# fp16 hi/lo split operands for the layer-modulation column sums and for the PEER sub-key scores, in place of fp32 matmuls

A Trainium2 kernel in Tile, reviewed for correctness before it was run.

## The reference

~~~python
import jax, jax.numpy as jnp
from jax import lax
import numpy as np
D_MODEL = 1024
BATCH = 1
SEQ = 256
DEPTH = 2
MIX_WIDTH = D_MODEL
POOL_WIDTH = MIX_WIDTH // 2
POOL_WINDOWS = (2, 4, 8, 16)
N_POOL_GROUPS = len(POOL_WINDOWS)
POOL_GROUP = POOL_WIDTH // N_POOL_GROUPS
ATTN_WIDTH = MIX_WIDTH - POOL_WIDTH
HEAD_DIM = 64
N_HEADS = ATTN_WIDTH // HEAD_DIM
N_KV_HEADS = 2
GQA_GROUP = N_HEADS // N_KV_HEADS
WINDOW = 128
BLOCK = 128
Q_OFF = POOL_WIDTH
K_OFF = Q_OFF + N_HEADS * HEAD_DIM
V_OFF = K_OFF + N_KV_HEADS * HEAD_DIM
IN_WIDTH = V_OFF + N_KV_HEADS * HEAD_DIM
N_KEYS = 128
N_EXPERTS = N_KEYS * N_KEYS
PEER_HEADS = 8
PEER_TOPK = 16
D_KEY = 256
D_HALF = D_KEY // 2
PEER_CHUNK = 128
RMS_EPS = 1e-6
N_MOD = 6
kernel_name = "hybrid_pool_swa_peer_adaln_trunk"
def rms_norm(x, g):
    xf = x.astype(jnp.float32)
    y = xf * lax.rsqrt(jnp.mean(xf * xf, axis=-1, keepdims=True) + RMS_EPS)
    return (y * g.astype(jnp.float32)).astype(x.dtype)
def alibi_slopes(n_heads):
    return jnp.exp2(-8.0 * jnp.arange(1, n_heads + 1, dtype=jnp.float32) / n_heads)
def multiscale_pool(p, pool_w, pool_scale):
    B, S, _ = p.shape
    pg = p.reshape(B, S, N_POOL_GROUPS, POOL_GROUP)
    cs = jnp.cumsum(pg.astype(jnp.float32), axis=1)
    pos1 = jnp.arange(1, S + 1, dtype=jnp.float32)
    means = []
    for g, w in enumerate(POOL_WINDOWS):
        cg = cs[:, :, g]
        lag = jnp.pad(cg, ((0, 0), (w, 0), (0, 0)))[:, :S]
        means.append((cg - lag) / jnp.minimum(pos1, float(w))[None, :, None])
    pooled = jnp.stack(means, axis=2).astype(p.dtype) - pg
    mixed = jnp.einsum('bsgc,gcd->bsgd', pooled, pool_w)
    return mixed.reshape(B, S, POOL_WIDTH) * pool_scale
def band_blocks(t, nb):
    B = t.shape[0]
    tb = t.reshape(B, nb, BLOCK, N_KV_HEADS, HEAD_DIM)
    prev = jnp.pad(tb, ((0, 0), (1, 0), (0, 0), (0, 0), (0, 0)))[:, :nb]
    return jnp.concatenate([prev, tb], axis=2)
def sliding_window_attention(q, k, v, sinks):
    B, S = q.shape[:2]
    nb = S // BLOCK
    qb = q.reshape(B, nb, BLOCK, N_KV_HEADS, GQA_GROUP, HEAD_DIM)
    kb = band_blocks(k, nb)
    vb = band_blocks(v, nb)
    scores = jnp.einsum('bnqkgd,bnskd->bnkgqs', qb, kb,
                        preferred_element_type=jnp.float32) * (HEAD_DIM ** -0.5)
    qi = jnp.arange(BLOCK)[:, None]
    sj = jnp.arange(2 * BLOCK)[None, :]
    dist = qi + BLOCK - sj
    band_ok = (dist >= 0) & (dist < WINDOW)
    blk = jnp.arange(nb)[:, None, None]
    valid = band_ok[None] & ((blk > 0) | (sj[None] >= BLOCK))
    slopes = alibi_slopes(N_HEADS).reshape(N_KV_HEADS, GQA_GROUP)
    bias = -slopes[:, :, None, None] * dist.astype(jnp.float32)
    scores = jnp.where(valid[None, :, None, None], scores + bias[None, None], -jnp.inf)
    sink = sinks.astype(jnp.float32).reshape(N_KV_HEADS, GQA_GROUP)[None, None, :, :, None, None]
    sink = jnp.broadcast_to(sink, scores.shape[:-1] + (1,))
    probs = jax.nn.softmax(jnp.concatenate([scores, sink], axis=-1), axis=-1)[..., :-1]
    out = jnp.einsum('bnkgqs,bnskd->bnqkgd', probs.astype(v.dtype), vb)
    return out.reshape(B, S, N_HEADS * HEAD_DIM)
def peer_ffn(h, wq, subkeys, u, v):
    B, S, D = h.shape
    T = B * S
    hf = h.reshape(T, D)
    q = (hf @ wq).reshape(T, PEER_HEADS, 2, D_HALF)
    s = jnp.einsum('thpd,pnd->thpn', q, subkeys, preferred_element_type=jnp.float32)
    top_s, top_i = lax.top_k(s, PEER_TOPK)
    cand = top_s[:, :, 0, :, None] + top_s[:, :, 1, None, :]
    best_s, best_j = lax.top_k(cand.reshape(T, PEER_HEADS, PEER_TOPK * PEER_TOPK), PEER_TOPK)
    i1 = jnp.take_along_axis(top_i[:, :, 0], best_j // PEER_TOPK, axis=-1)
    i2 = jnp.take_along_axis(top_i[:, :, 1], best_j % PEER_TOPK, axis=-1)
    expert = (i1 * N_KEYS + i2).reshape(T, PEER_HEADS * PEER_TOPK)
    gate = jax.nn.softmax(best_s, axis=-1).reshape(T, PEER_HEADS * PEER_TOPK).astype(h.dtype)
    nc = T // PEER_CHUNK
    def expert_block(args):
        hc, ec, gc = args
        uc = jnp.take(u, ec, axis=0)
        a = jnp.einsum('cd,ced->ce', hc, uc)
        act = jax.nn.gelu(a, approximate=False) * gc
        vc = jnp.take(v, ec, axis=0)
        return jnp.einsum('ce,ced->cd', act, vc)
    out = lax.map(expert_block, (hf.reshape(nc, PEER_CHUNK, D),
                                 expert.reshape(nc, PEER_CHUNK, -1),
                                 gate.reshape(nc, PEER_CHUNK, -1)))
    return out.reshape(B, S, D)
def setup_inputs(seed: int = 0) -> dict:
    key = jax.random.key(seed)
    ks = jax.random.split(key, 20)
    f32 = jnp.float32
    nrm = lambda k, shape, s: jax.random.normal(k, shape, f32) * s
    return {
        "x": nrm(ks[0], (BATCH, SEQ, D_MODEL), 1.0),
        "c": nrm(ks[1], (BATCH, D_MODEL), 1.0),
        "w_ada": nrm(ks[2], (DEPTH, D_MODEL, N_MOD * D_MODEL), 0.5 * D_MODEL ** -0.5),
        "b_ada": nrm(ks[3], (DEPTH, N_MOD * D_MODEL), 0.02),
        "norm1_g": 1.0 + nrm(ks[4], (DEPTH, D_MODEL), 0.05),
        "norm2_g": 1.0 + nrm(ks[5], (DEPTH, D_MODEL), 0.05),
        "w_in": nrm(ks[6], (DEPTH, D_MODEL, IN_WIDTH), D_MODEL ** -0.5),
        "pool_w": nrm(ks[7], (DEPTH, N_POOL_GROUPS, POOL_GROUP, POOL_GROUP), POOL_GROUP ** -0.5),
        "pool_scale": 1.0 + nrm(ks[8], (DEPTH, POOL_WIDTH), 0.1),
        "q_norm_g": 1.0 + nrm(ks[9], (DEPTH, HEAD_DIM), 0.05),
        "k_norm_g": 1.0 + nrm(ks[10], (DEPTH, HEAD_DIM), 0.05),
        "attn_sinks": nrm(ks[11], (DEPTH, N_HEADS), 0.5),
        "mix_norm_g": 1.0 + nrm(ks[12], (DEPTH, MIX_WIDTH), 0.05),
        "w_out": nrm(ks[13], (DEPTH, MIX_WIDTH, D_MODEL), MIX_WIDTH ** -0.5),
        "peer_wq": nrm(ks[14], (DEPTH, D_MODEL, PEER_HEADS * D_KEY), D_MODEL ** -0.5),
        "peer_subkeys": nrm(ks[15], (DEPTH, 2, N_KEYS, D_HALF), D_HALF ** -0.5),
        "peer_u": nrm(ks[16], (DEPTH, N_EXPERTS, D_MODEL), D_MODEL ** -0.5),
        "peer_v": nrm(ks[17], (DEPTH, N_EXPERTS, D_MODEL), PEER_HEADS ** -0.5),
    }
def reference(x, c, w_ada, b_ada, norm1_g, norm2_g, w_in, pool_w, pool_scale, q_norm_g,
              k_norm_g, attn_sinks, mix_norm_g, w_out, peer_wq, peer_subkeys, peer_u, peer_v):
    B, S, D = x.shape
    cond = jax.nn.silu(c)
    for l in range(DEPTH):
        mod = (cond @ w_ada[l] + b_ada[l])[:, None, :]
        sh1, sc1, g1, sh2, sc2, g2 = jnp.split(mod, N_MOD, axis=-1)
        h = rms_norm(x, norm1_g[l]) * (1.0 + sc1) + sh1
        proj = h @ w_in[l]
        p = proj[..., :Q_OFF]
        q = proj[..., Q_OFF:K_OFF].reshape(B, S, N_HEADS, HEAD_DIM)
        k = proj[..., K_OFF:V_OFF].reshape(B, S, N_KV_HEADS, HEAD_DIM)
        v = proj[..., V_OFF:].reshape(B, S, N_KV_HEADS, HEAD_DIM)
        q = rms_norm(q, q_norm_g[l])
        k = rms_norm(k, k_norm_g[l])
        pool_out = multiscale_pool(p, pool_w[l], pool_scale[l])
        attn_out = sliding_window_attention(q, k, v, attn_sinks[l])
        y = jnp.concatenate([pool_out, attn_out], axis=-1).reshape(B, S, 2, MIX_WIDTH // 2)
        y = rms_norm(y, jnp.ones((MIX_WIDTH // 2,), jnp.float32)).reshape(B, S, MIX_WIDTH) * mix_norm_g[l]
        x = x + g1 * (y @ w_out[l])
        h2 = rms_norm(x, norm2_g[l]) * (1.0 + sc2) + sh2
        x = x + g2 * peer_ffn(h2, peer_wq[l], peer_subkeys[l], peer_u[l], peer_v[l])
    return x
_drawn_inputs = setup_inputs
def setup_inputs(seed=0):
    import zlib
    import numpy as np
    out = dict(_drawn_inputs(seed))
    spreads = {}
    factors = {'norm2_g': 3.08, 'q_norm_g': 5.081, 'k_norm_g': 5.027, 'attn_sinks': 8.0}
    for name, (base, spread) in spreads.items():
        noise = np.random.default_rng([zlib.crc32(name.encode()), seed]).standard_normal(out[name].shape)
        drawn = base * np.exp(spread * noise) if base else spread * noise
        out[name] = __import__('jax').numpy.asarray(drawn.astype(out[name].dtype))
    for name, factor in factors.items():
        out[name] = (out[name] * factor).astype(out[name].dtype)
    return out
~~~

## The kernel before

This version passed the check below.

Parts that the change does not touch are left out, as marked.

~~~python
from contextlib import ExitStack
import concourse.bass as bass
import concourse.tile as tile
from concourse import mybir
from concourse._compat import with_exitstack
F32 = mybir.dt.float32
F16 = mybir.dt.float16
I32 = mybir.dt.int32
U16 = mybir.dt.uint16
AF = mybir.ActivationFunctionType
ALU = mybir.AluOpType
AX = mybir.AxisListType
L = 2
D = 1024
T = 256
P = 128
H = 8
EPS = 1e-6
WS = 256.0
VS = 16.0
GS = 16.0
NEG = -3.0e38
NTAIL = 5
NPOOL = 0
NSC = 5
SMALL = 25
NQ = 5
XAT = 3
TAT = 10
NCOL = 74
_INS = ["x", "cc", "adar", "win", "wout", "wq", "u", "v", "cols", "brow", "pw", "psc",
        "snk", "skt", "msk", "band", "cst", "iota", "ident16"]
class Arena:
    def __init__(self, ap, lo, hi):
        self.ap, self.at, self.hi = ap, lo, hi
    def f(self, n, dt=F32):
        w = n if dt in (F32, I32) else (n + 1) // 2
        w = (w + 7) // 8 * 8
        assert self.at + w <= self.hi, (self.at, w, self.hi)
        r = self.ap[:, self.at:self.at + w]
        self.at += w
# ... lines 42 to 44 left out
class Stream:
# ... lines 46 to 52 left out
    def _dma(self, upto):
        while self.nd <= min(upto, len(self.items) - 1):
            if self.items[self.nd][3:]:
                t = self.hl.tile([P, 2048], F16, name="hlt", tag="hl").bitcast(F32)
            else:
                t = self.raw.tile([P, 1024], F32, name="rawt", tag="raw")
            self.dma_ins.append(self.nc.sync.dma_start(t, self.items[self.nd][0]).ins)
            self.rt[self.nd] = t
            self.nd += 1
    def split(self, r, scale, hi, lo):
        self.hi_ins = self.nc.scalar.activation(hi, r, AF.Copy, scale=scale).ins
        self.lo_ins = self.nc.vector.scalar_tensor_tensor(lo, in0=r, scalar=scale, in1=hi, op0=ALU.mult,
                                                          op1=ALU.subtract).ins
    def _conv(self, upto):
        while self.ncv <= min(upto, self.limit, len(self.items) - 1):
            i = self.ncv
            self._dma(i)
            scale = self.items[i][1]
            if scale is not None:
                t = self.hl.tile([P, 2048], F16, name="hlt", tag="hl")
                hi, lo = t[:, :1024], t[:, 1024:]
                self.split(self.rt.pop(i), scale, hi, lo)
                self.ct[i] = (hi, lo)
            self.ncv += 1
    def get(self, kind):
# ... lines 78 to 81 left out
        self.at += 1
        return self.ct.pop(i) if self.items[i][1] is not None else self.rt.pop(i)
    def advance(self, ahead=None):
        self.limit = len(self.items)
        self._conv(self.at + (self.ac if ahead is None else ahead))
    def kind(self):
        return self.items[self.at][2] if self.at < len(self.items) else None
@with_exitstack
def trunk(ctx, tc, ins, out):
    nc = tc.nc
    act_e, dve, pe = nc.scalar, nc.vector, nc.tensor
    const = ctx.enter_context(tc.tile_pool(name="const", bufs=1))
    raw = ctx.enter_context(tc.tile_pool(name="raw", bufs=5))
    hl = ctx.enter_context(tc.tile_pool(name="hl", bufs=5))
    oh = ctx.enter_context(tc.tile_pool(name="oh", bufs=2))
    small = ctx.enter_context(tc.tile_pool(name="small", bufs=2))
    ps = ctx.enter_context(tc.tile_pool(name="ps", bufs=2, space=bass.MemoryType.PSUM))
    def pmm():
        return ps.tile([P, 512], F32, name="mm", tag="mm", bufs=2)
    def pacc():
        return ps.tile([P, 512], F32, name="acc", tag="acc", bufs=4)
    def pg():
        return ps.tile([P, 512], F32, name="g", tag="g", bufs=2)
    act = const.tile([P, P * T], F32, name="act")
    act3 = act.rearrange("p (i t) -> p i t", t=T)
    HALF = P * T // 2
    PRE = 10 * 1024
    FREE = PRE + 2560
    junk = act[:, PRE + 2048:PRE + 2304].bitcast(F16)
    x_sb = const.tile([P, 2, D], F32, name="x_sb")
    hbuf = const.tile([P, 2, 8, T], F16, name="hbuf")
    hhi, hlo = hbuf[:, 0], hbuf[:, 1]
    cst = const.tile([P, 256], F32, name="cst")
    ident, blk1 = cst[:, :128], cst[:, 128:256]
    id16 = const.tile([P, 128], F16, name="id16")
    iot = const.tile([P, 128, 2], F16, name="iot")
    iot16 = const.tile([P, 16], F16, name="iot16")
    ones = const.tile([P, 128], F32, name="ones")
    cols = const.tile([P, L, NCOL], F32, name="cols")
    cc = const.tile([P, 8], F32, name="cc")
    eps = const.tile([P, 1], F32, name="eps")
    cond = const.tile([P, 8], F32, name="cond")
    mod = const.tile([P, L, 4, 8], F32, name="mod")
    grow1 = const.tile([P, D], F32, name="grow1")
    acc_a = const.tile([P, D], F32, name="acc_a")
    pk = const.tile([P, 4, T], F16, name="pk")
    wg = const.tile([P, L, 8], F32, name="wg")
    nc.sync.dma_start(cc, ins["cc"])
    nc.gpsimd.dma_start(cst, ins["cst"])
    nc.gpsimd.dma_start(cols, ins["cols"])
    nc.gpsimd.dma_start(id16, ins["ident16"])
    nc.gpsimd.dma_start(iot, ins["iota"])
    dve.memset(ones, 1.0)
    dve.memset(eps, EPS)
    dve.tensor_scalar_mul(wg, cols[:, :, 64:72], WS)
    def conv_items(a, n, s, kind):
        return [(a[j], s, kind) for j in range(n)]
    def spread(main, bg, lo, hi):
        o = list(main[:lo])
        n = hi - lo
        for i in range(n):
            o += bg[i * len(bg) // n:(i + 1) * len(bg) // n]
            o.append(main[lo + i])
        return o + list(main[hi:])
    SH1, SC1, G1, SH2, SC2, G2 = range(6)
    def ada_rows(l, c):
        return conv_items(ins["adar"][l, c], 8, None, ("row", l, c))
    def paired(c0, c1):
        return [t for a, b in zip(ada_rows(0, c0), ada_rows(0, c1)) for t in (a, b + (True,))]
    items = []
    items += paired(SC1, SH1)
    items += conv_items(ins["win"][0], 10, None, "pre")
    vend = [0, 0]
    items += paired(SC2, SH2)
    items += [t + (True,) if n % 2 else t for n, t in enumerate(ada_rows(0, G1))]
    items += conv_items(ins["wout"][0], 8, None, "pre")
    for l in range(L):
        if l == 1:
            items += conv_items(ins["wout"][1], 8, None, "pre")
        items += conv_items(ins["wq"][l], 16, WS, "w")
        uu = conv_items(ins["u"][l], 128, WS, "u")
        vv = conv_items(ins["v"][l], 128, VS, "v")
        if l == 0:
            uu = spread(uu, ada_rows(1, SC1) + ada_rows(1, SH1), 8, 126)
            pre = conv_items(ins["win"][1], 10, None, "pre")
            vv = spread(vv, ada_rows(0, G2) + ada_rows(1, G1) + ada_rows(1, SC2) + ada_rows(1, SH2) + pre, 66, 126)
        else:
            vv = spread(vv, ada_rows(1, G2), 66, 126)
        items += uu + vv
# ... lines 171 to 173 left out
    nc.sync.dma_start(x_sb, ins["x"])
    last = {}
    def held(fn):
        with tc.issue_after(last["act"]), tc.issue_after(last["dve"]):
            fn()
    def rsqrt(out_ap, ss_ap, scale, n):
        v, t, y = (small.tile([P, 24], F32, name=nm, bufs=3)[:, :n] for nm in ("rs_v", "rs_t", "rs_y"))
        act_e.activation(y, ss_ap, AF.Ln, scale=scale, bias=eps)
        dve.tensor_scalar(v, ss_ap, scale, EPS, op0=ALU.mult, op1=ALU.add)
        last["act"] = act_e.activation(y, y, AF.Exp, scale=-0.5).ins
        dve.tensor_tensor(out=t, in0=y, in1=y, op=ALU.mult)
        dve.scalar_tensor_tensor(t, in0=t, scalar=-0.5, in1=v, op0=ALU.mult, op1=ALU.mult)
        dve.scalar_tensor_tensor(out_ap, in0=t, scalar=1.5, in1=y, op0=ALU.add, op1=ALU.mult)
    tabs = [act_e.activation(cond, cc, AF.Silu)]
    def load_exp_tables():
        with tc.issue_after(tabs[-1].ins):
            act_e.preload_act_table_set("natural_log_exp_and_others")
    SLOT = {SC1: 0, SH1: 1, SC2: 2, SH2: 3}
    GAIN = {SC1: 48, SC2: 56}
    def mod_finish(l, c, src, j0, n):
        o = mod[:, l, SLOT[c], j0:j0 + n]
        dve.tensor_tensor(out=o, in0=src, in1=cols[:, l, c * 8 + j0:c * 8 + j0 + n], op=ALU.add)
        if c in GAIN:
            dve.scalar_tensor_tensor(o, in0=o, scalar=1.0, in1=cols[:, l, GAIN[c] + j0:GAIN[c] + j0 + n],
                                     op0=ALU.add, op1=ALU.mult)
    ada_at = {}
    def ada_cols(l, c, acc, pt):
        for j in range(8):
            pe.matmul(pt[:, j:j + 1], lhsT=acc[:, j * 128:(j + 1) * 128], rhs=ones[:, 0:1], start=True,
                      stop=True)
        mod_finish(l, c, pt[:, 0:8], 0, 8)
    def ada_step(psum, dst=None, acc=None, pool=False):
        acc = acc_a if acc is None else acc
        kind = st.kind()
        _, l, c = kind
        wt = st.get(kind)
        k = ada_at.get(kind, 0)
        ada_at[kind] = k + 1
        sc = cond[:, k:k + 1]
        row = c not in SLOT
        if k == 0 and row:
            nc.gpsimd.memset(acc, 0.0)
            nc.gpsimd.dma_start(acc[0:1, :], ins["brow"][l, 0 if c == G1 else 1])
        if pool:
            t = acc if k == 0 and not row else wt
            act_e.activation(t, wt, AF.Copy, scale=sc)
            if t is not acc:
                nc.gpsimd.tensor_tensor(out=acc, in0=acc, in1=t, op=ALU.add)
        elif k == 0 and not row:
            dve.tensor_scalar_mul(acc, wt, sc)
        else:
            last["ada"] = dve.scalar_tensor_tensor(acc, in0=wt, scalar=sc, in1=acc, op0=ALU.mult, op1=ALU.add).ins
        if k < 7:
            return
        if not row:
            if psum is not None:
                ada_cols(l, c, acc, psum())
            return
        g = dst[c]
        for h in range(2):
            pt = psum()
            s = slice(h * 512, (h + 1) * 512)
            pe.matmul(pt, lhsT=ones, rhs=acc[:, s], start=True, stop=True)
            act_e.activation(g[:, s], pt, AF.Copy, scale=GROW[c])
    GROW = {G1: 1.0 / WS, G2: 1.0 / (VS * GS)}
    condb = act[:, PRE + 512:PRE + 768].rearrange("p (k m) -> p k m", k=8)
    selb = act[:, PRE + 768:PRE + 1024].rearrange("p (h m) -> p h m", h=2)
    def mod_pair(bank, ks):
        got = []
        for q in (0, 2):
            kind = st.kind()
            k = ada_at.get(kind, 0)
            ada_at[kind] = k + 1
            got.append((q, k, st.get(kind)))
        def mm(q, k, wt):
            for h in range(2):
                o = 32 * (q + h)
                last["mod"] = pe.matmul(bank[o:o + 32, :], lhsT=condb[:, k], rhs=wt[:, h * 512:(h + 1) * 512],
                                        start=k < 8 // ks, stop=k >= 8 - 8 // ks).ins
        mm(*got[1])
        with tc.issue_after(last["mod"]):
            mm(*got[0])
    def mod_cols(cs, bank, rows):
        act_e.copy(rows, bank)
        pt = pacc()
        for s in range(4):
            pe.matmul(pt[:, s * 4:s * 4 + 4], lhsT=rows[:, s * 128:(s + 1) * 128], rhs=ident[:, 0:128:32],
                      start=True, stop=True)
        pv = pt[:, 0:16].rearrange("p (s q) -> p q s", q=4)
        for n, c in enumerate(cs):
            o = mod[:, 0, SLOT[c]]
            dve.tensor_tensor(out=o.rearrange("p (q s) -> p q s", q=2), in0=pv[:, 2 * n:2 * n + 2],
                              in1=cols[:, 0, c * 8:c * 8 + 8].rearrange("p (q s) -> p q s", q=2), op=ALU.add)
            if c in GAIN:
                dve.scalar_tensor_tensor(o, in0=o, scalar=1.0, in1=cols[:, 0, GAIN[c]:GAIN[c] + 8],
                                         op0=ALU.add, op1=ALU.mult)
    def mod_grow(bank, bias, rows, g):
        dve.tensor_tensor(out=rows, in0=bank, in1=bias, op=ALU.add)
        for h in range(2):
            pt = pg()
            pe.matmul(pt, lhsT=selb[:, h], rhs=rows, start=True, stop=True)
            act_e.activation(g[:, h * 512:(h + 1) * 512], pt, AF.Copy, scale=GROW[G1])
    def mm_u(pt, w, hi, lo):
        wh, wl = (a.rearrange("p (k c) -> p k c", k=8) for a in w)
        n = 0
        for k in range(8):
            for a, b in ((wh, hi), (wh, lo), (wl, hi)):
                last["u"] = pe.matmul(pt, lhsT=a[:, k], rhs=b[:, k], start=n == 0, stop=n == 23).ins
                n += 1
    def mm_v(acc, w, ahi, alo, first, end):
        wh, wl = w
        for n, (a, b) in enumerate(((ahi, wh), (ahi, wl), (alo, wh))):
            for h in range(2):
                last["mm"] = pe.matmul(acc[h], lhsT=a, rhs=b[:, h * 512:(h + 1) * 512], start=first and n == 0,
                                       stop=end and n == 2).ins
    def residual(acc, grow, tmp, tt):
        for h in range(2):
            s = slice(h * 512, (h + 1) * 512)
            dve.tensor_tensor(out=tmp[h], in0=acc[h], in1=grow[:, s], op=ALU.mult)
            dve.tensor_tensor(out=x_sb[:, tt, s], in0=x_sb[:, tt, s], in1=tmp[h], op=ALU.add)
    def residuals(product, accs, grow, tmp, norm, extra, after):
        product(0)
        residual(accs[0], grow, tmp, 0)
        r = norm.tile(0)
        product(1)
        with tc.issue_after(last["mm"]):
            norm.turn(0, r)
            extra()
        residual(accs[1], grow, tmp, 1)
        after(0)
        norm.turn(1, norm.tile(1))
        after(1)
    class Norm:
        def __init__(self):
            self.pts = {}
        def tile(self, tt):
            ss, s2, r = (small.tile([P, n], F32, name=nm) for n, nm in ((2, "n_ss"), (1, "n_s2"), (1, "n_r")))
            for h in range(2):
                act_e.activation(junk, x_sb[:, tt, h * 512:(h + 1) * 512], AF.Square,
                                 accum_out=ss[:, h:h + 1])
            dve.tensor_tensor(out=s2, in0=ss[:, 0:1], in1=ss[:, 1:2], op=ALU.add)
            rsqrt(r, s2, 1.0 / D, 1)
            return r
        def turn(self, tt, r):
            self.pts[tt] = [pmm(), pg()]
            dg = act[:, PRE + 2304 + tt * 128:PRE + 2304 + tt * 128 + 128]
            last["dve"] = dve.tensor_scalar_mul(dg, ident, r).ins
            for k in range(8):
                pe.matmul(self.pts[tt][k // 4][:, k % 4 * 128:k % 4 * 128 + 128],
                          lhsT=x_sb[:, tt, k * 128:(k + 1) * 128], rhs=dg, start=True, stop=True)
        def finish(self, tt, hf, gcol, scol, hi, lo):
            ts = slice(tt * 128, tt * 128 + 128)
            for kp, pt in enumerate(self.pts[tt]):
                f = hf[kp].rearrange("p (k t) -> p k t", t=128)
                for kk in range(4):
                    k = kp * 4 + kk
                    act_e.activation(f[:, kk], pt[:, kk * 128:(kk + 1) * 128], AF.Identity,
                                     scale=gcol[:, k:k + 1], bias=scol[:, k:k + 1])
                ks = slice(kp * 4, kp * 4 + 4)
                dve.tensor_copy(hi[:, ks, ts], f)
                dve.tensor_tensor(out=lo[:, ks, ts], in0=f, in1=hi[:, ks, ts], op=ALU.subtract)
    pre = []
    slots = [0]
    def take_pre(n, scales=None):
        for i in range(n):
            o = slots[0] % 10 * 1024
            slots[0] += 1
            h2 = act[:, o:o + 1024].bitcast(F16)
            pre.append((h2[:, :1024], h2[:, 1024:]))
            st.split(st.get("pre"), scales[:, i:i + 1] if scales is not None else WS, *pre[-1])
    def mixer(l, ending):
        a = Arena(act, FREE, P * T)
        tmp = [act[:, PRE + 1024 + h * 512:PRE + 1536 + h * 512] for h in range(2)]
        tok = [slice(0, 128), slice(128, 256)]
        msk = a.f(H * 256).rearrange("p (h s) -> p h s", h=H)
        pw = a.f(512)
        snk, nsnk, gk = a.f(8), a.f(8), a.f(1)
        band = a.f(4 * 3 * 128).rearrange("p (g b t) -> p g b t", g=4, b=3)
        hm = a.f(2 * 8 * T, F16).rearrange("p (a k t) -> p a k t", a=2, k=8)
        hf = [a.f(512) for _ in range(2)]
        sq = a.f(512)
        qs_, kn = a.f(512), a.f(128)
        qT = a.f(4 * T).rearrange("p (c t) -> p c t", c=4)
        kT = a.f(T)
        vt = a.f(T).rearrange("p (s c) -> p s c", s=2)
        pb = a.f(2 * 512).rearrange("p (s c) -> p s c", s=2)
        pool = a.f(512)
        S = [a.f(H * (128 + 128 * n)).rearrange("p (h s) -> p h s", h=H) for n in range(2)]
        PT = [a.f((1 + n) * 8 * 128).rearrange("p (s h q) -> p s h q", s=1 + n, h=8) for n in range(2)]
# ... lines 363 to 367 left out
        def small_loads():
# ... lines 369 to 371 left out
            nc.sync.dma_start(pw, ins["pw"][l])
            nc.sync.dma_start(pool, ins["psc"][l])
            dve.tensor_scalar_mul(nsnk, snk, -1.0)
            dve.tensor_tensor(out=pw, in0=pw, in1=pool, op=ALU.mult)
            dve.tensor_tensor(out=gk, in0=cols[:, l, 72:73], in1=cols[:, l, 73:74], op=ALU.mult)
            dve.tensor_scalar_mul(gk, gk, 0.125 / WS)
        wins, banks = [], {}
        def project(n, part):
            if part == "kv":
                pt = banks[n, part] = pmm()[:, :256]
                tiles = [(0, k // 4, slice(k % 4 * 256, k % 4 * 256 + 256)) for k in range(8)]
            else:
                pt = banks[n, part] = pacc()
                c0 = 512 * (part == "p")
                tiles = [(0, 2 + k, slice(c0, c0 + 512)) for k in range(8)]
            for k, (_, i, cs) in enumerate(tiles):
                wh, wl = wins[i]
                for m, (b, w) in enumerate(((0, wh), (0, wl), (1, wh))):
                    pe.matmul(pt, lhsT=hm[:, b, k, tok[n]], rhs=w[:, cs], start=k + m == 0, stop=k == 7 and m == 2)
        def prepare(n):
            kv, q = banks.pop((n, "kv")), banks.pop((n, "q"))
            act_e.activation(qs_[:, 0:128], kv[:, 0:128], AF.Square, scale=1.0 / WS)
            act_e.activation(sq, q, AF.Square, scale=1.0 / WS)
            dve.tensor_reduce(out=ssq[n][:, 8:10], in_=qs_[:, 0:128].rearrange("p (h d) -> p h d", h=2), axis=AX.X,
                              op=ALU.add)
            dve.tensor_reduce(out=ssq[n][:, 0:8], in_=sq.rearrange("p (h d) -> p h d", h=8), axis=AX.X, op=ALU.add)
            dve.tensor_scalar_mul(qs_, q, 1.0 / WS)
            pt = pg()
            for c in range(4):
                pe.transpose(pt[:, c * 128:c * 128 + 128], qs_[:, c * 128:c * 128 + 128], ident)
            act_e.copy(qT[:, :, tok[n]], pt.rearrange("p (c t) -> p c t", c=4))
            rsqrt(rq[n], ssq[n], 1.0 / 64, 10)
            dve.tensor_tensor(out=kn.rearrange("p (h d) -> p h d", h=2),
# ... lines 405 to 494 left out
        if l == 0:
# ... lines 496 to 501 left out
            rs = [norm.tile(tt) for tt in range(2)]
# ... lines 503 to 524 left out
            norm1(1)
        else:
            small_loads()
            wins += [pre.pop(0) for _ in range(10)]
# ... lines 529 to 544 left out
        if l == 0:
            st.limit = st.at + 31
            with tc.high_priority():
                bank = pacc()
                for n in range(8):
                    mod_pair(bank, 8)
                mod_cols((SC2, SH2), bank, acc_a[:, :512])
        prepare(1)
        project(1, "p")
        keep_p(1)
        if l == 0:
            with tc.high_priority():
                bank = pacc()
                for n in range(4):
                    mod_pair(bank, 4)
                mod_grow(bank, bias, acc_a[:, 512:], grow1)
        else:
            st.limit = st.at + 7
        take_pre(8, wg[:, l])
        accs = [[pacc() for _ in range(2)] for _ in range(2)]
        ws = [pre.pop(0) for _ in range(8)]
        def product(tt):
            for k in range(8):
                mm_v(accs[tt], ws[k], hhi[:, k, tok[tt]], hlo[:, k, tok[tt]], k == 0, k == 7)
            if tt == 0:
                with tc.high_priority():
                    scores(1)
                    pooled(1)
                    apply(1)
                st.advance(4)
        q5 = act[:, HALF - NQ * T:HALF].rearrange("p (j t) -> p j t", t=T)
        wqs = []
        norm2 = Norm()
        def first_queries(tt):
            norm2.finish(tt, hf, mod[:, l, 2], mod[:, l, 3], hhi, hlo)
            if not wqs:
                ahead, st.ac = st.ac, 0
                wqs.extend(st.get("w") for _ in range(NQ))
                st.ac = ahead
            ts = tok[tt]
            for j0 in range(0, NQ, 4):
                n = min(4, NQ - j0)
                pt = pacc()
                for j in range(n):
                    mm_u(pt[:, j * 128:(j + 1) * 128], wqs[j0 + j], hhi[:, :, ts], hlo[:, :, ts])
                act_e.activation(q5[:, j0:j0 + n, ts],
                                 pt[:, :n * 128].rearrange("p (j t) -> p j t", t=128), AF.Copy, scale=1.0 / WS)
        residuals(product, accs, grow1, tmp, norm2, lambda: None, first_queries)
        return q5
    def peer(l, q5):
        a = Arena(act, HALF, P * T)
        skt = a.f(256).rearrange("p (s n) -> p s n", s=2)
        nc.gpsimd.dma_start(skt, ins["skt"][l])
        sc = [a.f(16 * 128).rearrange("p (j n) -> p j n", j=16) for _ in range(2)]
        qj = [a.f(T) for _ in range(3)]
        tmp = [a.f(128) for _ in range(2)]
        V = [a.f(256).rearrange("p (j r) -> p j r", j=16) for _ in range(2)]
        I = [a.f(256, U16).rearrange("p (j r) -> p j r", j=16) for _ in range(2)]
        def top16(vals, idx, src, t):
            dve.max(vals[:, 0:8], src)
            dve.max_index(idx[:, 0:8], vals[:, 0:8], src)
            dve.match_replace(out=t, in_to_replace=vals[:, 0:8], in_values=src, imm_value=NEG)
            dve.max(vals[:, 8:16], t)
            dve.max_index(idx[:, 8:16], vals[:, 8:16], t)
        def picks():
            If = [a.f(256, F16).rearrange("p (j r) -> p j r", j=16) for _ in range(2)]
            cand = a.f(8 * 112).rearrange("p (h m) -> p h m", h=8)
            B = a.f(256).rearrange("p (h r) -> p h r", h=16)
            J = a.f(256, U16).rearrange("p (h r) -> p h r", h=16)
            gt = a.f(256).rearrange("p (h r) -> p h r", h=16)
            m, t1, t2, ja = (a.f(256) for _ in range(4))
            jh = [a.f(512, F16).rearrange("p (n t) -> p n t", t=2) for _ in range(2)]
            o1 = a.f(2048, F16).rearrange("p (h r j) -> p h r j", h=8, r=16)
            o2 = a.f(2048, F16).rearrange("p (h r j) -> p h r j", h=8, r=16)
            ip = a.f(512, F16).rearrange("p (t s n) -> p t s n", t=2, s=2)
            gsum = a.f(16)
            gp = [a.f(256, F16) for _ in range(2)]
            Ji = a.f(256, I32)
            for j4 in range(4):
                for tt in range(2):
                    for j in range(j4 * 4, j4 * 4 + 4):
                        top16(V[tt][:, j], I[tt][:, j], sc[tt][:, j], tmp[j % 2])
                        yield
            V2 = [v.rearrange("p (h s) r -> p h s r", s=2) for v in V]
            I2 = [i.rearrange("p (h s) r -> p h s r", s=2) for i in If]
            for tt in range(2):
                dve.tensor_copy(If[tt], I[tt])
                for n, (alo, an, bn, c0) in enumerate(((0, 4, 16, 0), (4, 12, 4, 64))):
                    dve.tensor_tensor(
                        out=cand[:, :, c0:c0 + an * bn].rearrange("p h (a b) -> p h a b", a=an),
                        in0=V2[tt][:, :, 0, alo:alo + an].unsqueeze(3).to_broadcast([P, 8, an, bn]),
                        in1=V2[tt][:, :, 1, 0:bn].unsqueeze(2).to_broadcast([P, 8, an, bn]), op=ALU.add)
                yield
                for h in range(8):
                    top16(B[:, tt * 8 + h], J[:, tt * 8 + h], cand[:, h], tmp[h % 2][:, 0:112])
                    yield
            dve.tensor_tensor(out=gt, in0=B, in1=B[:, :, 0:1].to_broadcast([P, 16, 16]), op=ALU.subtract)
            yield
            dve.tensor_copy(Ji, J.rearrange("p h r -> p (h r)"))
# ... lines 644 to 646 left out
            dve.tensor_scalar(t1, s4, 4.0, None, op0=ALU.is_ge)
            dve.scalar_tensor_tensor(t2, in0=s2, scalar=-12.0, in1=s4, op0=ALU.add, op1=ALU.subtract)
            dve.tensor_tensor(out=t2, in0=t2, in1=t1, op=ALU.mult)
            twice = [v.unsqueeze(2).to_broadcast([P, 256, 2]) for v in (t2, s4)]
            dve.tensor_tensor(out=jh[0], in0=twice[0], in1=twice[1], op=ALU.add)
            yield
            dve.tensor_scalar(s4, Ji, 15, None, op0=ALU.bitwise_and)
            dve.tensor_scalar(s2, Ji, 3, None, op0=ALU.bitwise_and)
            dve.tensor_tensor(out=t2, in0=s2, in1=s4, op=ALU.subtract)
            dve.tensor_tensor(out=t2, in0=t2, in1=t1, op=ALU.mult)
            dve.tensor_tensor(out=jh[1], in0=twice[0], in1=twice[1], op=ALU.add)
            yield
            def gate_split():
# ... lines 660 to 667 left out
            def turn(tt):
                pt = pg().bitcast(F16)
                ts = slice(tt * 128, tt * 128 + 128)
                for q, src in enumerate((ip[:, tt, 0], ip[:, tt, 1], gp[0][:, ts], gp[1][:, ts])):
                    pe.transpose(pt[:, q * 128:q * 128 + 128], src, id16)
                act_e.copy(pk[:, :, ts], pt[:, 0:512].rearrange("p (q t) -> p q t", q=4))
            for tt in range(2):
                for s in range(2):
# ... lines 676 to 681 left out
                    yield
                    if tt == 0 and s == 0:
                        act_e.activation(gt, gt, AF.Exp)
                    dve.tensor_tensor(out=o2, in0=o1,
                                      in1=I2[tt][:, :, s].unsqueeze(2).to_broadcast([P, 8, 16, 16]), op=ALU.mult)
                    yield
                    for w, (so, do) in ((8, (o2, o1)), (4, (o1, o2)), (2, (o2, o1))):
                        dve.tensor_tensor(out=do[:, :, :, 0:w], in0=so[:, :, :, 0:w], in1=so[:, :, :, w:2 * w],
                                          op=ALU.add)
                    dve.tensor_tensor(out=ip[:, tt, s].rearrange("p (h r) -> p h r", h=8), in0=o1[:, :, :, 0],
                                      in1=o1[:, :, :, 1], op=ALU.add)
                    yield
                    if tt == 1 and s == 0:
                        turn(0)
                        yield
# ... lines 697 to 701 left out
        NPICK = 32 + 2 * 9 + 4 + 2 * 7
        def gates():
            for r in range(2):
                for t0 in range(0, T, 8):
                    pv = [pk[:, q, t0:t0 + 8].rearrange("p (c t) -> p c t", t=2).unsqueeze(2)
                          for q in range(4)]
                    lt = oh.tile([P, 4, 128, 2], F16, name="lt")
                    rt = oh.tile([P, 4, 64, 2], F16, name="rt", bufs=1)
                    rh = oh.tile([P, 4, 64, 2], F16, name="rh")
                    rl = oh.tile([P, 4, 64, 2], F16, name="rl")
                    dve.tensor_tensor(out=lt, in0=iot.unsqueeze(1).to_broadcast([P, 4, 128, 2]),
                                      in1=pv[0].to_broadcast([P, 4, 128, 2]), op=ALU.is_equal)
                    dve.tensor_tensor(out=rt,
                                      in0=iot[:, 64 * r:64 * r + 64].unsqueeze(1).to_broadcast([P, 4, 64, 2]),
                                      in1=pv[1].to_broadcast([P, 4, 64, 2]), op=ALU.is_equal)
                    dve.tensor_tensor(out=rh, in0=rt, in1=pv[2].to_broadcast([P, 4, 64, 2]), op=ALU.mult)
                    dve.tensor_tensor(out=rl, in0=rt, in1=pv[3].to_broadcast([P, 4, 64, 2]), op=ALU.mult)
                    g = pg()
                    g3 = g.rearrange("p (t i) -> p t i", t=8)
                    for t in range(8):
                        pe.matmul(g3[:, t], lhsT=lt[:, t // 2, :, t % 2], rhs=rl[:, t // 2, :, t % 2],
                                  start=True, stop=False)
                        pe.matmul(g3[:, t], lhsT=lt[:, t // 2, :, t % 2], rhs=rh[:, t // 2, :, t % 2],
                                  start=False, stop=True)
                    av = act3[:, 64 * r:64 * r + 64, t0:t0 + 8]
                    dve.tensor_tensor(out=av, in0=av, in1=g3.rearrange("p t i -> p i t"), op=ALU.mult)
                    yield
        pick = picks()
        gate = gates()
        done = 0
        qs = [q5[:, j] for j in range(NQ)] + [None] * (16 - NQ)
        sps = None
        def key_scores(j):
            nonlocal sps
            if j % 4 == 0:
                sps = [pacc(), pacc()]
            for tt in range(2):
                pe.matmul(sps[tt][:, (j % 4) * 128:(j % 4) * 128 + 128],
                          lhsT=qs[j][:, tt * 128:tt * 128 + 128], rhs=skt[:, j % 2], start=True, stop=True)
            if j % 4 == 3:
                for tt in range(2):
                    act_e.copy(sc[tt][:, j - 3:j + 1].rearrange("p j n -> p (j n)"), sps[tt])
        st.advance(3)
        for j in range(16):
            if j >= NQ:
                pt = pmm()[:, :T]
                mm_u(pt, st.get("w"), hhi, hlo)
                qs[j] = qj[j % 3]
                act_e.activation(qs[j], pt, AF.Copy, scale=1.0 / WS)
            if j:
                key_scores(j - 1)
            if j >= 6:
                next(pick)
                done += 1
        for ip_ in range(64):
            pt = pmm()
            for b in range(2):
                while isinstance(st.kind(), tuple):
                    ada_step(pg)
                mm_u(pt[:, b * T:(b + 1) * T], st.get("u"), hhi, hlo)
                if ip_ == 0 and b == 0:
                    key_scores(15)
            act_e.activation(act[:, ip_ * 512:(ip_ + 1) * 512], pt, AF.Gelu, scale=1.0 / WS)
            if ip_ < 32:
                while done < (NPICK if ip_ == 31 else min(NPICK - 1, 10 + (NPICK - 11) * (ip_ + 1) // 30)):
                    with tc.issue_after(st.hi_ins), tc.issue_after(st.lo_ins), tc.issue_after(last["u"]):
                        next(pick)
                    done += 1
            else:
                next(gate)
        grow2 = act[:, PRE:PRE + 1024]
        tmp = [act[:, PRE + 1024 + h * 512:PRE + 1536 + h * 512] for h in range(2)]
        accs = [[pacc() for _ in range(2)] for _ in range(2)]
        hb = hbuf.rearrange("p a k t -> p (a k t)")
        tail = []
        for i in range(128):
            while st.kind() != "v":
                if st.kind() == "pre":
                    take_pre(1)
                else:
                    ada_step(pmm, {G1: grow1, G2: grow2})
            if i % 2 == 0:
                slot = (i // 2) % 4
                ahi = hb[:, slot * 1024:slot * 1024 + 512]
                alo = hb[:, slot * 1024 + 512:slot * 1024 + 1024]
                src = act[:, i * T:(i + 2) * T]
                for tt in range(2 if i % 64 == 0 else 1):
                    h, lo, f = (v.rearrange("p (i t) -> p i t", t=T)[:, :, tt * 128:tt * 128 + 128]
                                if i % 64 == 0 else v for v in (ahi, alo, src))
                    tabs.append(act_e.activation(h, f, AF.Copy))
                    dve.tensor_tensor(out=lo, in0=f, in1=h, op=ALU.subtract)
            st.limit = min(st.limit, vend[l])
            w = st.get("v")
# ... lines 795 to 797 left out
            if i >= 128 - NTAIL:
                tail.append(mm)
            elif i % 64 == 0:
                mm(0)
                held_mm = mm
            elif i % 64 == 1:
                mm(0)
                held_mm(1)
                mm(1)
            else:
                mm(0)
                mm(1)
            if i < 64 and i % 2:
                next(gate)
        assert next(gate, 0) == 0 and next(pick, 0) == 0
# ... lines 813 to 829 left out
def layout(inputs):
# ... lines 831 to 852 left out
    r["cols"] = c(np.concatenate(
        [colform(f["b_ada"]), colform(f["norm1_g"]), colform(f["norm2_g"]), colform(f["mix_norm_g"][:, rows]),
         colform(np.tile(f["q_norm_g"], (1, 2))), colform(np.tile(f["k_norm_g"], (1, 2)))], axis=2))
# ... lines 856 to 878 left out
def kernel(**inputs):
# ... lines 880 to 885 left out
    for name in _INS:
        a = laid[name]
        arrays[f"in_{name}_dram"] = a
        args[name] = nc.dram_tensor(f"in_{name}_dram", a.shape, mybir.dt.from_np(a.dtype),
                                    kind="ExternalInput").ap()
    out = nc.dram_tensor("out_0_dram", (T, D), F32, kind="ExternalOutput").ap()
# ... lines 892 to 896 left out
~~~

## The change

The remaining fp32 matmuls on two paths become fp16 matmuls on hi/lo pairs. At the last trip of `ada_step`, the accumulated row is scaled by `WS` and split into two fp16 halves laid over the finished weight tile, then summed against `ones16`. For the PEER scores, the queries (scaled by `QS`) and the sub-keys (scaled by `WS`) are each split, three products are accumulated, and the scale is undone when the scores leave PSUM. Parameters of `ada_step` and `mod_finish` that no longer serve are removed.

~~~diff
--- before.py
+++ after.py
@@ -17,8 +17,9 @@
 H = 8
 EPS = 1e-6
 WS = 256.0
 VS = 16.0
+QS = 16.0
 GS = 16.0
 NEG = -3.0e38
 NTAIL = 5
 NPOOL = 0
@@ -116,8 +117,9 @@
     id16 = const.tile([P, 128], F16, name="id16")
     iot = const.tile([P, 128, 2], F16, name="iot")
     iot16 = const.tile([P, 16], F16, name="iot16")
     ones = const.tile([P, 128], F32, name="ones")
+    ones16 = const.tile([P, 128], F16, name="ones16")
     cols = const.tile([P, L, NCOL], F32, name="cols")
     cc = const.tile([P, 8], F32, name="cc")
     eps = const.tile([P, 1], F32, name="eps")
     cond = const.tile([P, 8], F32, name="cond")
@@ -131,8 +133,9 @@
     nc.gpsimd.dma_start(cols, ins["cols"])
     nc.gpsimd.dma_start(id16, ins["ident16"])
     nc.gpsimd.dma_start(iot, ins["iota"])
     dve.memset(ones, 1.0)
+    dve.memset(ones16, 1.0)
     dve.memset(eps, EPS)
     dve.tensor_scalar_mul(wg, cols[:, :, 64:72], WS)
     def conv_items(a, n, s, kind):
         return [(a[j], s, kind) for j in range(n)]
@@ -189,53 +192,52 @@
         with tc.issue_after(tabs[-1].ins):
             act_e.preload_act_table_set("natural_log_exp_and_others")
     SLOT = {SC1: 0, SH1: 1, SC2: 2, SH2: 3}
     GAIN = {SC1: 48, SC2: 56}
-    def mod_finish(l, c, src, j0, n):
-        o = mod[:, l, SLOT[c], j0:j0 + n]
-        dve.tensor_tensor(out=o, in0=src, in1=cols[:, l, c * 8 + j0:c * 8 + j0 + n], op=ALU.add)
+    def mod_finish(l, c, src):
+        o = mod[:, l, SLOT[c]]
+        dve.scalar_tensor_tensor(o, in0=src, scalar=1.0 / WS, in1=cols[:, l, c * 8:c * 8 + 8], op0=ALU.mult,
+                                 op1=ALU.add)
         if c in GAIN:
-            dve.scalar_tensor_tensor(o, in0=o, scalar=1.0, in1=cols[:, l, GAIN[c] + j0:GAIN[c] + j0 + n],
+            dve.scalar_tensor_tensor(o, in0=o, scalar=1.0, in1=cols[:, l, GAIN[c]:GAIN[c] + 8],
                                      op0=ALU.add, op1=ALU.mult)
     ada_at = {}
-    def ada_cols(l, c, acc, pt):
-        for j in range(8):
-            pe.matmul(pt[:, j:j + 1], lhsT=acc[:, j * 128:(j + 1) * 128], rhs=ones[:, 0:1], start=True,
-                      stop=True)
-        mod_finish(l, c, pt[:, 0:8], 0, 8)
-    def ada_step(psum, dst=None, acc=None, pool=False):
-        acc = acc_a if acc is None else acc
+    def ada_step(psum, dst=None):
         kind = st.kind()
         _, l, c = kind
         wt = st.get(kind)
         k = ada_at.get(kind, 0)
         ada_at[kind] = k + 1
         sc = cond[:, k:k + 1]
         row = c not in SLOT
         if k == 0 and row:
-            nc.gpsimd.memset(acc, 0.0)
-            nc.gpsimd.dma_start(acc[0:1, :], ins["brow"][l, 0 if c == G1 else 1])
-        if pool:
-            t = acc if k == 0 and not row else wt
-            act_e.activation(t, wt, AF.Copy, scale=sc)
-            if t is not acc:
-                nc.gpsimd.tensor_tensor(out=acc, in0=acc, in1=t, op=ALU.add)
-        elif k == 0 and not row:
-            dve.tensor_scalar_mul(acc, wt, sc)
+            nc.gpsimd.memset(acc_a, 0.0)
+            nc.gpsimd.dma_start(acc_a[0:1, :], ins["brow"][l, 0 if c == G1 else 1])
+        if k == 0 and not row:
+            dve.tensor_scalar_mul(acc_a, wt, sc)
         else:
-            last["ada"] = dve.scalar_tensor_tensor(acc, in0=wt, scalar=sc, in1=acc, op0=ALU.mult, op1=ALU.add).ins
+            dve.scalar_tensor_tensor(acc_a, in0=wt, scalar=sc, in1=acc_a, op0=ALU.mult, op1=ALU.add)
         if k < 7:
             return
+        parts = wt.bitcast(F16)
+        parts = parts[:, :1024], parts[:, 1024:]
+        act_e.activation(parts[0], acc_a, AF.Copy, scale=WS)
+        dve.scalar_tensor_tensor(parts[1], in0=acc_a, scalar=WS, in1=parts[0], op0=ALU.mult, op1=ALU.subtract)
         if not row:
-            if psum is not None:
-                ada_cols(l, c, acc, psum())
+            pt = psum()
+            for j in range(8):
+                for n, part in enumerate(parts):
+                    pe.matmul(pt[:, j:j + 1], lhsT=part[:, j * 128:(j + 1) * 128], rhs=ones16[:, 0:1],
+                              start=n == 0, stop=n == 1)
+            mod_finish(l, c, pt[:, 0:8])
             return
         g = dst[c]
         for h in range(2):
             pt = psum()
             s = slice(h * 512, (h + 1) * 512)
-            pe.matmul(pt, lhsT=ones, rhs=acc[:, s], start=True, stop=True)
-            act_e.activation(g[:, s], pt, AF.Copy, scale=GROW[c])
+            for n, part in enumerate(parts):
+                pe.matmul(pt, lhsT=ones16, rhs=part[:, s], start=n == 0, stop=n == 1)
+            act_e.activation(g[:, s], pt, AF.Copy, scale=GROW[c] / WS)
     GROW = {G1: 1.0 / WS, G2: 1.0 / (VS * GS)}
     condb = act[:, PRE + 512:PRE + 768].rearrange("p (k m) -> p k m", k=8)
     selb = act[:, PRE + 768:PRE + 1024].rearrange("p (h m) -> p h m", h=2)
     def mod_pair(bank, ks):
@@ -340,8 +342,11 @@
             slots[0] += 1
             h2 = act[:, o:o + 1024].bitcast(F16)
             pre.append((h2[:, :1024], h2[:, 1024:]))
             st.split(st.get("pre"), scales[:, i:i + 1] if scales is not None else WS, *pre[-1])
+    def q_parts(hi, lo, pt):
+        act_e.activation(hi, pt, AF.Copy, scale=QS / WS)
+        dve.scalar_tensor_tensor(lo, in0=pt, scalar=QS / WS, in1=hi, op0=ALU.mult, op1=ALU.subtract)
     def mixer(l, ending):
         a = Arena(act, FREE, P * T)
         tmp = [act[:, PRE + 1024 + h * 512:PRE + 1536 + h * 512] for h in range(2)]
         tok = [slice(0, 128), slice(128, 256)]
@@ -571,9 +576,9 @@
                     scores(1)
                     pooled(1)
                     apply(1)
                 st.advance(4)
-        q5 = act[:, HALF - NQ * T:HALF].rearrange("p (j t) -> p j t", t=T)
+        q5 = act[:, HALF - NQ * T:HALF].bitcast(F16).rearrange("p (n j t) -> p n j t", n=2, t=T)
         wqs = []
         norm2 = Norm()
         def first_queries(tt):
             norm2.finish(tt, hf, mod[:, l, 2], mod[:, l, 3], hhi, hlo)
@@ -586,18 +591,21 @@
                 n = min(4, NQ - j0)
                 pt = pacc()
                 for j in range(n):
                     mm_u(pt[:, j * 128:(j + 1) * 128], wqs[j0 + j], hhi[:, :, ts], hlo[:, :, ts])
-                act_e.activation(q5[:, j0:j0 + n, ts],
-                                 pt[:, :n * 128].rearrange("p (j t) -> p j t", t=128), AF.Copy, scale=1.0 / WS)
+                q_parts(*(q5[:, m, j0:j0 + n, ts] for m in range(2)),
+                        pt[:, :n * 128].rearrange("p (j t) -> p j t", t=128))
         residuals(product, accs, grow1, tmp, norm2, lambda: None, first_queries)
         return q5
     def peer(l, q5):
         a = Arena(act, HALF, P * T)
         skt = a.f(256).rearrange("p (s n) -> p s n", s=2)
         nc.gpsimd.dma_start(skt, ins["skt"][l])
+        skh, skl = (a.f(256, F16).rearrange("p (s n) -> p s n", s=2) for _ in range(2))
+        act_e.activation(skh, skt, AF.Copy, scale=WS)
+        dve.scalar_tensor_tensor(skl, in0=skt, scalar=WS, in1=skh, op0=ALU.mult, op1=ALU.subtract)
         sc = [a.f(16 * 128).rearrange("p (j n) -> p j n", j=16) for _ in range(2)]
-        qj = [a.f(T) for _ in range(3)]
+        qj = [[a.f(T, F16) for _ in range(2)] for _ in range(3)]
         tmp = [a.f(128) for _ in range(2)]
         V = [a.f(256).rearrange("p (j r) -> p j r", j=16) for _ in range(2)]
         I = [a.f(256, U16).rearrange("p (j r) -> p j r", j=16) for _ in range(2)]
         def top16(vals, idx, src, t):
@@ -728,27 +736,29 @@
                     yield
         pick = picks()
         gate = gates()
         done = 0
-        qs = [q5[:, j] for j in range(NQ)] + [None] * (16 - NQ)
+        qs = [(q5[:, 0, j], q5[:, 1, j]) for j in range(NQ)] + [None] * (16 - NQ)
         sps = None
         def key_scores(j):
             nonlocal sps
             if j % 4 == 0:
                 sps = [pacc(), pacc()]
             for tt in range(2):
-                pe.matmul(sps[tt][:, (j % 4) * 128:(j % 4) * 128 + 128],
-                          lhsT=qs[j][:, tt * 128:tt * 128 + 128], rhs=skt[:, j % 2], start=True, stop=True)
+                for n, (b, sk) in enumerate(((0, skh), (0, skl), (1, skh))):
+                    pe.matmul(sps[tt][:, (j % 4) * 128:(j % 4) * 128 + 128],
+                              lhsT=qs[j][b][:, tt * 128:tt * 128 + 128], rhs=sk[:, j % 2], start=n == 0, stop=n == 2)
             if j % 4 == 3:
                 for tt in range(2):
-                    act_e.copy(sc[tt][:, j - 3:j + 1].rearrange("p j n -> p (j n)"), sps[tt])
+                    act_e.activation(sc[tt][:, j - 3:j + 1].rearrange("p j n -> p (j n)"), sps[tt], AF.Copy,
+                                     scale=1.0 / (QS * WS))
         st.advance(3)
         for j in range(16):
             if j >= NQ:
                 pt = pmm()[:, :T]
                 mm_u(pt, st.get("w"), hhi, hlo)
                 qs[j] = qj[j % 3]
-                act_e.activation(qs[j], pt, AF.Copy, scale=1.0 / WS)
+                q_parts(*qs[j], pt)
             if j:
                 key_scores(j - 1)
             if j >= 6:
                 next(pick)
~~~

## The check

The check is the build for the chip, then a run in the instruction-level simulator with its race detector on. The run must end, and the outputs must be finite and agree with the reference within bounds. The ways it can end:

A. it passes
B. a data race: two accesses to the same memory (SBUF, PSUM or DRAM) that nothing orders, a PSUM bank conflict among them
C. a semaphore race: a wait that different increments can meet, or an increment or clear that is not ordered with a wait and can change what the wait sees
D. deadlock or hang: instructions wait on each other for ever, whether the build finds the cycle, the simulator stops, or the run times out
E. NaN or inf turns up in an output or on the way
F. wrong values: finite, but they differ from the reference by more than the check allows
G. a read of memory that was never written or still holds another tile's data, or an access out of bounds
H. the build refuses the kernel: no space, an operand or instruction that the hardware rules do not allow, or a check of the builder such as low-precision accumulation
I. the chip stops the program with an error

## The review, before the run

**SBUF space (least trusted).** `ones16` adds 256 bytes per partition to a kernel that is nearly full.
- Rounding tiles to 32 bytes, the visible `const` tiles were 161056.
- `raw` and `hl` are 20480 each and `oh` is 9216. The visible `small` tags are about 1056.
- That gives 212288 before and 212544 after.
- The Trainium skill's SBUF page puts the usable part near 208 KiB, which is 212992. A few hundred bytes remain for whatever the omitted lines take from `small`.
- The mixer's per-token statistics most likely sit in the arena, which has about 2400 free words at that point. It should fit, but not by much.

**Arena in `peer`.** `skh` and `skl` add 128 words each. The `qj` pairs still take 768 words. Summed through `Ji`, the arena uses about 12560 of 16384 words. Safe.

**Overlay on the weight tile.** `parts = wt.bitcast(F16)` covers the 4096 bytes of a `raw` tile exactly.
- The last reader of `wt` as fp32 is the DVE accumulate into `acc_a`. The ACT write of `parts[0]` follows it as a tracked WAR.
- `parts[1]` reads `parts[0]` as a tracked RAW.
- Every kind that reaches `ada_step` is a plain three-tuple item. The `(True,)` items in `hl` go through `mod_pair`.
- `acc_a` is rewritten by the next kind only after both split reads, again tracked.

**Slots and deadlock.** The raw slot is now held until the PE matmuls finish, and those need a `pg` or `pmm` slot.
- A cycle would need a pick held behind `st.hi_ins`, with that split waiting for a raw tile five items later than an ada step not yet traced.
- With five `hl` buffers, conversion lookahead should be at most four items, so the split belongs to an earlier item. The exact `ac` is in omitted lines.
- `q_parts` holds `pmm` and `pacc` until the DVE read. All of those waits point backward in program order.

**PSUM groups.** In `ada_step` each column runs `start=n == 0, stop=n == 1` and finishes before the next column starts. In `key_scores` three products finish per 128-column block before the next block starts in that bank.
- By the skill's PSUM page, a later start clears the bank's bits but not its data, so finished columns survive.
- Tile keeps TensorE instructions on one bank of a tensor in queue order, so a ready `parts[0]` matmul cannot slip between a pair.
- ACT and DVE both read `pt` in `q_parts`, but `lo` needs `hi`, so they cannot overlap. Only one DVE operand is in PSUM.

**Shapes.** `q5` is 1280 fp32 words, or 2560 fp16, which is 2 × 5 × 256.
- Slices `q5[:, m, j0:j0 + n, ts]` match `pt` viewed as `[P, n, 128]` for n = 4 and n = 1.
- Both token halves and both parts are written before `key_scores(0)`.
- Gelu reaches `q5` only near `ip_` 29 to 31, long after its last read.
- `qj[j % 3]` is rewritten after `key_scores(j-3)` was traced.

**Scales.**
- Scores carry `QS * WS` and the copy divides by it.
- `mod_finish` multiplies by `1.0 / WS` before the bias.
- The gate rows of `ada_step` use `GROW[c] / WS`. The bias in `acc_a[0:1, :]` is scaled with its row, so it comes back correctly.
- All factors are powers of two.

**Range and precision.**
- Queries of perhaps 20 times 16 give 320. Sub-keys of 0.35 times 256 give 90. Ada rows are around 10. All are far below fp16's limit.
- The dropped lo·lo term and the rounding of lo are about 2^-22 relative. The query projection in `mm_u` already has an error of that size.
- A top-16 swap would need a near tie, and the candidate swapped would carry little softmax weight.

**Removed names.** `ada_cols`, `last["ada"]`, `acc=` and `pool=` have no visible remaining users. The visible calls are `ada_step(pg)` and `ada_step(pmm, {...})`. The item order gives layer 0's early modulation to `mod_pair`, so a hidden caller is unlikely.

Chances: A 78%, B 2%, C 1%, D 4%, E 1%, F 5%, G 1%, H 7%, I 1%.
Forecast: A.

## The result

The version passed the check. It also gave the right result on a Trainium2 chip.

## Which parts matter

Each of these was run through the same check:

- the change without its part at lines 732 to 750 (from `qs = [q5[:, j] for j in range(NQ)] + [None] * (16 - NQ)`) of the kernel before: was refused by the build ("IndexError: index 2 for dimension 1 is out of range [0, 2) for [128, 2, 5, 256]. Note bass does not support negative indexing. /   line 901, in kernel: trunk(tc, args, out) /   line 836, in trunk: ending = peer(l, mixer(l, ending))")

## Why

The version passed the check, so the places below held. Except for the one run with a part left out, the slips named are reasoned from the code and were not run.

**Layout of the first queries.** `q5` is now `.rearrange("p (n j t) -> p n j t", n=2, t=T)`, so dimension 1 is the hi/lo part and dimension 2 the query. The new `qs` list indexes it as `(q5[:, 0, j], q5[:, 1, j])`. Without the part holding that list, `key_scores` and the later queries, the build stops with "index 2 for dimension 1 is out of range [0, 2) for [128, 2, 5, 256]". The old `q5[:, j]` fails at the third of its `NQ` indices. The run stopped there, so it says nothing about the scores or scales in the same part.

**PSUM groups.** The eight column sums share one bank. `for n, part in enumerate(parts)` is the inner loop, so each column gets hi, then lo, before the next column starts. The Trainium skill's PSUM page says a starting matmul clears the written bits of its whole bank on the quadrants it writes, but no data. With the two loops swapped, each later column's start would clear earlier columns' bits. By that page, on the chip seven columns would then be overwritten by their lo part alone, giving wrong values (not run). `key_scores` likewise finishes three products per 128-column block before another block starts.

**Reused weight tile.** `parts` lies over `wt`, whose last fp32 reader is the accumulate into `acc_a`. The ACT write of `parts[0]` follows that read as a write-after-read dependency, and `parts[1]` reads `parts[0]`. The splits read `acc_a`, not `wt`; a split from `wt` itself would overwrite its own input and leave out the other seven weight tiles and the `cond` scale (not run).

**Scales.** Each factor has its inverse.
- `mod_finish` multiplies by `1.0 / WS` before adding the bias.
- The gate rows of `ada_step` use `GROW[c] / WS`, and their bias entered `acc_a` before the split.
- The scores leave PSUM with `scale=1.0 / (QS * WS)`. Without that factor the top-16 order would stay, but the exponent's argument would be 4096 times too large and the gates wrong (not run).

**Precision.** The dropped lo·lo term is about 2^-22 relative, and `mm_u` already drops the same term. The outputs agreed within the bounds. By how much is not shown.

**Query buffers.** A `qj` pair is two `a.f(T, F16)` blocks of 128 words, the same total as one fp32 block. `q_parts(*qs[j], pt)` rewrites a pair three trips later, and `key_scores(j - 3)` has been traced by then. The Gelu output first reaches `q5` at `ip_` 29, since `q5` starts at word 15104 and each trip writes 512. The last read of `q5` is `key_scores(4)`, called at `j` = 5.

**Space.** `ones16` adds 256 bytes per partition, and the build accepted it. The margin left is not shown.

The evidence does not settle whether each lo part is needed, whether `QS` matters, or whether the change is faster.

## On a chip

PSUM bank conflicts, which by the Trainium skill's PSUM page the hardware neither arbitrates nor stalls, are among the races that the check looks for. A simulator pass alone leaves open how the chip rounds the fp16 splits. The code orders the two readers of `pt` in `q_parts` because `lo` reads `hi`, and the run on a Trainium2 chip gave the right result.

## The review in hindsight

The forecast was right. The deciding steps were the PSUM grouping, where the review noted that each column or block finishes before the next one starts in its bank, and the scale list, where every factor was matched with its inverse. Its shape check of `q5` dealt with the tile at which the one left-out run stopped: that run reports the same [128, 2, 5, 256] layout that the review's 2 × 5 × 256 count gives.

The review named SBUF space as least trusted, with a few hundred bytes counted as free. The build found room, so that was a fair doubt that the printed lines could not close. No real flaw shows in its reasoning. The slot argument relied on the lookahead value in omitted lines and said so; the pass rules out a deadlock in this version but does not confirm that particular argument.

## What to carry to other kernels

When an fp32 operand becomes a hi/lo pair, change the producer's layout and every consumer's index together; here an old index on the new layout was refused by the build. When several column groups share a PSUM bank, keep each group's products in the inner loop, since a starting matmul clears the written bits of the whole bank on its quadrants. Follow every scale factor from the split to the place where the result leaves PSUM, and check that biases are added on the right side of it.
